# A change to a kernel

A Trainium2 kernel in raw Bass. Each change is traced through the code before it is run; then its result is given, and at the end why.

## The inputs

From the reference program:

~~~python
D_MODEL = 1024
BATCH = 1
SEQ = 512
DEPTH = 1
CHUNK = 64
N_MEM = 256
HEAD_DIM = 64
D_MIX = D_MODEL
FOX_HEADS = D_MIX // 2 // HEAD_DIM
CHK_HEADS = D_MIX // 2 // HEAD_DIM
D_FOX = FOX_HEADS * HEAD_DIM
D_CHK = CHK_HEADS * HEAD_DIM
LEFT_CHUNKS = 8
BAND = (LEFT_CHUNKS + 1) * CHUNK
MAX_REL = 128
N_REL = 2 * MAX_REL + 1
Q_BLOCK = 128
MEM_HEADS = 4
MEM_HEAD_DIM = D_MODEL // MEM_HEADS
D_FF = 4 * D_MODEL
EPS = 1e-6
D_IN = 3 * D_FOX + FOX_HEADS + 3 * D_CHK
D_MIX_2 = D_MODEL
ATT_HEADS = 8
ATT_KV_HEADS = 2
ATT_HEAD_DIM = 64
WINDOW = 128
ATT_BLOCK = 128
GLA_HEADS = 4
GLA_DK = 64
GLA_DV = 128
GLA_GATE_RANK = 16
GLA_TAU = 16.0
GLA_CHUNK = 64
PEER_HEADS = 8
PEER_QDIM = 256
N_KEYS = 128
N_EXPERTS = N_KEYS * N_KEYS
PEER_TOPK = 16
PEER_BLOCK = 128
NORM_EPS = 1e-6
ATT_Q_W = ATT_HEADS * ATT_HEAD_DIM
ATT_KV_W = ATT_KV_HEADS * ATT_HEAD_DIM
GLA_QK_W = GLA_HEADS * GLA_DK
GLA_V_W = GLA_HEADS * GLA_DV
IN_WIDTH = sum(IN_SIZES)
_drawn_inputs = setup_inputs
def setup_inputs(seed=0):
    out = dict(first_inputs(seed))
    for name, value in second_inputs(seed + 1).items():
        if name != "x":
            out[name + "_2"] = value
    return out
def setup_inputs(seed=0):
    import zlib
    import numpy as np
    out = dict(_drawn_inputs(seed))
    spreads = {}
    factors = {'b_ada_2': 6.126,
     'norm1_w_2': 8.0,
     'attn_sinks_2': 8.0,
     'gla_gate_bias_2': 8.0,
     'gla_norm_w_2': 8.0,
     'norm2_w_2': 8.0,
     'peer_wq_2': 7.655,
     'peer_subkeys_2': 7.643,
     'peer_u_2': 8.0,
     'peer_v_2': 7.606,
     'final_norm_w_2': 2.736}
    for name, (base, spread) in spreads.items():
        noise = np.random.default_rng([zlib.crc32(name.encode()), seed]).standard_normal(out[name].shape)
        drawn = base * np.exp(spread * noise) if base else spread * noise
        out[name] = __import__('jax').numpy.asarray(drawn.astype(out[name].dtype))
    for name, factor in factors.items():
        out[name] = (out[name] * factor).astype(out[name].dtype)
    return out
~~~

## The kernel

This version passes the check below. Parts that the changes do not touch are left out, as marked.

~~~python
from contextlib import ExitStack
import numpy as np
import concourse.bass as bass
from concourse import mybir
F32 = mybir.dt.float32
F32R = mybir.dt.float32r
BF16 = mybir.dt.bfloat16
U32 = mybir.dt.uint32
ALU = mybir.AluOpType
ACT = mybir.ActivationFunctionType
AX = mybir.AxisListType
P = 128
TOK = 512
NB = TOK // P
D = 1024
KT = D // P
COLS = 512
HALF = 256
EPS = 1e-6
NEG = -1e30
HEADS = 8
HD = 64
SPAN = 64
MAX_REL = 128
REL_W = TOK + P - 1
MEM = 256
MB = MEM // P
MEM_HEADS = 4
MEM_HD = D // MEM_HEADS
FF_T = 4 * D // P // 2
SWA_HEADS = 8
GLA_HEADS = 4
GLA_DV = 128
GLA_RANK = 16
GLA_TAU = 16.0
GLA_HALVES = [1, 2, 4, 8, 16, 32, 64, 128, 256]
FADE_SWA, FADE_DVE = 5, 6
MASKED_DVE = 6
PEER_HEADS = 8
TOPK = 16
SLOTS = PEER_HEADS * TOPK
N_KEYS = 128
CAND_PARTS = [(0, 1, 16), (1, 1, 8), (2, 2, 5), (4, 4, 3), (8, 8, 1)]
CAND = sum(na * nb for _, na, nb in CAND_PARTS)
assert all(any(a0 <= a < a0 + na and TOPK // (a + 1) <= nb for a0, na, nb in CAND_PARTS) for a in range(TOPK))
RING = 8
TURNS = SLOTS // RING
LAG = 80
TAIL = 64
QUARTERS = 4
W_SLOTS = 3
C_IN, C_OUT, C_MK, C_MV, C_MQ, C_MO, C_FF1, C_FF2, C_IN2, C_OUT2, C_END = (
    0, 12, 16, 20, 24, 28, 32, 40, 64, 74, 76)
G_IN, G_OUT, G_MK, G_MV, G_MQ, G_MO, G_FF1, G_FF2, G_IN2, G_OUT2 = (
    0, 24, 32, 40, 44, 52, 60, 76, 108, 130)
C_ROUND, G_ROUND = 16, FF_T + 2 * NB
C_CHK, G_CHK = C_IN + 6, G_IN + 12
C_GV, G_GV = C_IN2 + 6, G_IN2 + 14
LATE = [(kind, b, i) for kind, b in (("mixed", 0), ("mixed", 1), ("out", 0), ("mixed", 2), ("mixed", 3), ("out", 1)) for i in range(2)]
LATE += [("turn", 0, i) for i in range(2)] + [("query", 0, i) for i in range(8)]
LATE += [("out", b, i) for i in range(2) for b in (2, 3)] + [("query", 0, i) for i in range(8, 16)]
LATE += [("turn", b, i) for b in range(1, NB) for i in range(2)]
LATE += [("query", 1, i) for i in range(16)]
def late(*event):
    return G_OUT2 + LATE.index(event)
(N_MIX, N_Y, N_MEM, N_MEMPRE, N_MEMY, N_FF, N_ATT2, N_PEER) = range(8)
NORMED = [N_MEMPRE, N_FF, N_ATT2, N_PEER]
SCALED = [N_MIX, N_Y, N_MEMPRE, N_MEMY, N_FF, N_ATT2]
STATS = {N_MIX: 0, N_Y: 4, N_MEM: 12, N_MEMPRE: 14, N_FF: 18, N_ATT2: 22, N_PEER: 26}
BLOCKS = {N_MIX: 0, N_Y: 4, N_MEM: 8, N_MEMPRE: 10, N_FF: 14, N_ATT2: 18, N_PEER: 22}
(GC_MIX, GC_Y, GC_MEMKV, GC_MEMPRE, GC_FF, GC_ATT2, GC_PEER) = range(7)
U_FOX, U_CHK, U_MEM, U_SWA, U_END = 0, 32, 64, 80, 112
def unit(u):
    if u < U_CHK:
        return "fox", u // NB, u % NB, (u % NB + 1) * P
    if u < U_MEM:
        return "chk", (u - U_CHK) // NB, u % NB, (u % NB + 1) * P
    if u < U_SWA:
        return "mem", (u - U_MEM) // NB, u % NB, MEM
    return "swa", (u - U_SWA) // NB, u % NB, (P if u % NB == 0 else 2 * P)
def build(nc, A, out):
    ctx = ExitStack()
    with ctx:
        def sb(name, shape, dt=F32):
            return ctx.enter_context(nc.sbuf_tensor(name, shape, dt))
        def sem(name):
            return ctx.enter_context(nc.semaphore(name))
        pair = [ctx.enter_context(nc.psum_tensor(f"bank{2 * i}_{2 * i + 1}", [P, 2 * COLS], F32)) for i in range(4)]
        bank = [pair[i // 2][:, i % 2 * COLS:(i % 2 + 1) * COLS] for i in range(8)]
        X = sb("x_res", [P, NB, D])
        XN = sb("x_norm", [P, NB, D])
        def below(*shapes):
            with ExitStack() as inner:
                return [inner.enter_context(nc.sbuf_tensor(name, shape, dt)) for name, shape, dt in shapes]
        HTH, = below(("h_T_high", [P, KT, TOK], F32R))
        HT = sb("h_T", [P, KT, TOK])
        HTL, = below(("h_T_low", [P, KT, TOK], F32R))
        GATE = sb("gate_rows", [P, 2, D])
        levelmask = sb("level_masks", [P, 8, P])
        FINROW = sb("final_gain_row", [P, D])
        WS, = below(("weights_split", [P, W_SLOTS, KT * COLS], F32R))
        W = sb("weights", [P, W_SLOTS, KT * COLS])
        _, WFL, WFH = below(("mixer_parts", [P, 14848], F32), ("w_forget_low", [P, KT * 72], F32R),
                            ("w_forget_high", [P, KT * 72], F32R))
        FHH, FHL = below(("hidden_high", [P, FF_T, TOK], F32R), ("hidden_low", [P, FF_T, TOK], F32R))
        AREA = sb("area", [P, 16384])
        SCR = sb("scratch", [P, 4096])
        GROW = sb("gain_row", [P, D])
        NWROW = sb("gla_norm_row", [P, COLS])
# ... lines 110 to 134 left out
        def area(lo, n, **dims):
            v = AREA[:, lo:lo + n]
            return v.rearrange("p (a b) -> p a b", **dims) if dims else v
# ... lines 138 to 159 left out
        def query_T(b, i):
            if b == 0:
                return pqT[:, i, :]
            if b < 3:
                return pqT12[:, i, b - 1, :]
            return pqT3a[:, i, :] if i < 4 else pqT3[:, i - 4, :]
# ... lines 166 to 169 left out
        def score_bank(u):
            return bank[(2, 7)[u % 2]] if u < U_CHK or u >= U_SWA else bank[(0, 1, 2, 7)[u % 4]]
        def woven_proj(g):
            return G_CHK <= g < G_OUT or G_GV <= g < G_OUT2
        def proj_bank(g):
            return bank[g % 2] if woven_proj(g) else bank[g % 4]
        def level_scores(n):
            return pair[n % 3].rearrange("p (r c) -> p r c", r=2)[:, :, 0:2 * P]
        def value_bank(b):
            return bank[(6, 7, 4, 5)[b]]
# ... lines 180 to 182 left out
        fade = [atto[:, 2 * i:2 * i + 2, :] for i in range(3)] + [XN[:, 2 * i:2 * i + 2, COLS:D] for i in range(2)]
        fade += [SCR[:, 1024 * i:1024 * (i + 1)].rearrange("p (j t) -> p j t", j=2) for i in range(3)] + [fade[2]]
        masked = SCR[:, 2048:4096].rearrange("p (a b) -> p a b", b=COLS)
        gq2 = HT[:, 0:4, :].rearrange("p (a j) t -> p a j t", a=2)
        gk2 = HT[:, 4:8, :].rearrange("p (a j) t -> p a j t", a=2)
        def scr(lo, n, dt=None, **dims):
            v = SCR[:, lo:lo + n]
            v = v.bitcast(dt) if dt else v
            return v.rearrange("p (a b) -> p a b", **dims) if dims else v
        topv, topi = scr(0, 256, b=TOPK), scr(256, 256, U32, b=TOPK)
        topf, bestv = scr(512, 64, b=TOPK), scr(576, 128, b=TOPK)
        bestp, bestf, eid = scr(704, 32, U32, b=TOPK), scr(736, 32, b=TOPK), scr(768, 32, b=TOPK)
        gates, expert = [scr(lo, 128, b=TOPK) for lo in (800, 1872)], scr(928, 256, U32, b=SLOTS)
        hid, wgt = scr(1184, 128), scr(1312, 128)
        gsum, ginv = scr(1448, 8), scr(1456, 8)
        iota = scr(1480, CAND)
        cand, candl, cande = (scr(1536 + 2 * CAND * i, 2 * CAND, b=CAND) for i in range(3))
        uring = [W[:, 2 - 2 * (k // 4), D * (k % 4):D * (k % 4 + 1)] for k in range(RING)]
        vring = [AREA[:, 2048 + D * k:2048 + D * (k + 1)] for k in range(RING)]
        onehot = [t[:, 0:TOPK * CAND].rearrange("p (k c) -> p k c", c=CAND)
                  for t in (levelmask[:].rearrange("p a b -> p (a b)"), SCR[:, 2048:3072])]
        token, acc, rowsum = [pair[2 - b % 2] for b in range(NB)], pair[2], SCR[:, 3072:4096]
        wdiag = GROW[:, 0:4 * P].rearrange("p (a b) -> p a b", b=P)
        def at_pe(b, r):
            return b < NB - 1 or r < TAIL or r % 2 == 1
        summed = [(b, r) for b in range(NB) for r in range(SLOTS) if at_pe(b, r)]
        def turn_of(b, r):
            return (SLOTS * b + r) // RING
        x_landed = [sem(f"x_landed{b}") for b in range(NB)]
        consts_landed, c_landed, rows_landed = map(sem, ("consts_landed", "c_landed", "rows_landed"))
        row1_landed, row2_landed, row3_landed, mem_landed, sub_landed = map(sem, ("row1_landed", "row2_landed", "row3_landed", "mem_landed", "sub_landed"))
        w_landed = [sem(f"w_landed{i}") for i in range(W_SLOTS)]
        ada_landed = [sem(f"ada_landed{i}") for i in range(3)]
        rel_landed = [sem(f"rel_landed{i}") for i in range(4)]
        u_landed, v_landed = ([sem(f"{t}_landed{i}") for i in range(RING)] for t in "uv")
        out_landed = sem("out_landed")
        w_used, ada_used, masks_ready, c_ready = map(sem, ("w_used", "ada_used", "masks_ready", "c_ready"))
# ... lines 220 to 223 left out
        proj_done, proj_out = sem("proj_done"), sem("proj_out")
# ... lines 225 to 256 left out
        def split_parts(c):
            s = c % W_SLOTS
            return W[:, s, 0:KT * HALF], WS[:, s, KT * HALF:2 * KT * HALF], WS[:, s, 0:KT * HALF]
# ... lines 260 to 263 left out
        def used(c):
            if ends[c]:
                return proj_done, sum(ends[:c + 1])
            return w_used, ends[:c + 1].count(0)
        @block.sync
        def _(sp):
# ... lines 270 to 279 left out
            for c in range(C_END):
# ... lines 281 to 308 left out
                if c == C_FF1 + 8:
                    sp.wait_ge(x_ready, 2 * NB)
                    sp.dma_start(GROW[:], A["gain_rows"][2].partition_broadcast(P)).then_inc(row2_landed, 16)
            sp.wait_ge(proj_done, G_OUT2)
            sp.dma_start(subT, A["subkeys"]).then_inc(sub_landed, 16)
            sp.dma_start(FINROW[:], A["gain_rows"][3].partition_broadcast(P)).then_inc(row3_landed, 16)
            sp.wait_ge(gq_ready, len(GLA_HALVES))
            sp.wait_ge(ga_done, NB * 8)
            sp.dma_start(wq[:, 0, :], A["w_pq"][0]).then_inc(wq_landed, 16)
# ... lines 318 to 325 left out
        def _(pool):
            steps = [0]
            def link(ins):
                steps[0] += 1
                ins.then_inc(pool_step, 1)
                pool.wait_ge(pool_step, steps[0])
            def split(c):
                raw, high, low = split_parts(c)
                pool.wait_ge(w_landed[c % W_SLOTS], 16 * (c // W_SLOTS + 1))
                link(pool.tensor_copy(high, raw))
                pool.tensor_tensor(low, raw, high.bitcast(F32), ALU.subtract).then_inc(w_split, 1)
# ... lines 337 to 359 left out
            for c in by_pool[3:]:
                split(c)
            pool.wait_ge(proj_done, G_OUT2)
            link(pool.memset(levelmask[:], 1.0))
            link(pool.tensor_copy(levelmask[:, 0, :], ident[:]))
            for n, m in enumerate(GLA_HALVES[:7]):
                g = levelmask[:, n + 1, :].rearrange("p (g r) -> p g r", r=2 * m)
                G = P // (2 * m)
# ... lines 368 to 371 left out
            def keys(l):
                pool.wait_ge(fade_out, l + 1)
                if l >= 2:
                    pool.wait_ge(ga_done, NB * l)
                pool.tensor_tensor(gk2[:, l % 2], gkT, fade[l], ALU.mult).then_inc(gk_ready, 1)
            for l in range(len(GLA_HALVES)):
                keys(l)
            pool.wait_ge(y_done, U_END)
            pool.wait_ge(go_ready, NB)
            pool.iota(iota, [[1, CAND]], 0, 0, allow_small_or_imprecise_dtypes=True).then_inc(claimed, 1)
            def up_row(b, r):
                k, turn = r % RING, turn_of(b, r)
                if r % (SLOTS // QUARTERS) == 0:
                    pool.wait_ge(expert_ready, QUARTERS * b + r // (SLOTS // QUARTERS) + 1)
                if turn == 0 and k % 4 == 0:
                    pool.wait_ge(proj_done, late("out", NB - 1, k // 4) + 1)
                if turn > 0:
                    pool.wait_ge(u_free[k], turn)
                index = bass.IndirectOffsetOnAxis(ap=expert[:, b % 2, r:r + 1], axis=0)
                pool.indirect_dma_start(uring[k], None, A["peer_u"], index).then_inc(u_landed[k], 16)
            def down_row(b, r):
                k, turn = r % RING, turn_of(b, r)
                if turn == 0 and k == 0:
                    pool.wait_ge(proj_done, G_OUT2 + len(LATE))
                if turn > 0:
                    pool.wait_ge(v_free[k], turn)
                index = bass.IndirectOffsetOnAxis(ap=expert[:, b % 2, r:r + 1], axis=0)
                pool.indirect_dma_start(vring[k], None, A["peer_v"], index).then_inc(v_landed[k], 16)
            for n in range(NB * SLOTS + LAG):
                if n >= LAG:
                    down_row((n - LAG) // SLOTS, (n - LAG) % SLOTS)
                if n < NB * SLOTS:
                    up_row(n // SLOTS, n % SLOTS)
        @block.scalar
        def _(act):
            steps = [0]
            def link(ins):
                steps[0] += 1
                ins.then_inc(act_step, 1)
                act.wait_ge(act_step, steps[0])
            def root(i, width):
                act.activation(ssq[:, i:i + 1], ssq[:, i:i + 1], ACT.Sqrt, scale=1.0 / width, bias=epsc[:]).then_inc(ss_ready, 1)
            def normed(n, b):
                i = STATS[n] + b
                act.wait_ge(rstd_ready, NB * NORMED.index(n) + b + 1)
                act.activation(XN[:, b, :], X[:, b, :], ACT.Copy, scale=rstd[:, i:i + 1]).then_inc(xn_ready, 1)
            def squares(n, b):
                if n == N_MIX:
                    act.wait_ge(x_landed[b], 16)
                else:
                    done = {N_MEMPRE: 0, N_FF: 1, N_ATT2: 2, N_PEER: 3}[n]
                    act.wait_ge(x_ready, NB * done + b + 1)
                i = STATS[n] + b
                link(act.activation(XN[:, b, :], X[:, b, :], ACT.Square, accum_out=ssq[:, i:i + 1]))
                root(i, D)
            def transposed(n, scale, bias=None):
                for k in range(KT):
                    j = KT * n + k
                    act.wait_ge(tp_done, j + 1)
                    src, high = bank[4 + j % 4][:], HTH[:, k, :]
                    if bias is not None:
                        ins = act.activation(src, src, ACT.Identity, scale=scale[:, k:k + 1], bias=bias[:, k:k + 1])
                    elif scale is not None:
                        ins = act.activation(high, src, ACT.Copy, scale=scale[:, k:k + 1])
                    else:
                        ins = act.copy(high, src)
                    ins.then_inc(scaled, 1)
            def evac(g, dst, rows=P, width=COLS, scale=1.0, lo=0):
                act.wait_ge(proj_done, g + 1)
                src = proj_bank(g)[0:rows, lo:lo + width]
                act.activation(dst, src, ACT.Copy, scale=scale).then_inc(proj_out, 1)
            def evac_post(s, first, following):
                for half in range(2):
                    for b in range(NB):
# ... lines 446 to 450 left out
                        else:
                            src = bank[g % 4][:]
                            act.wait_ge(proj_done, g + 1)
                            link(act.copy(to, src))
                            act.activation(src, src, ACT.Square, accum_out=t).then_inc(proj_out, 1)
# ... lines 456 to 506 left out
            def chunk_projections(u):
                n = u // 2 - 1
                if u % 2 or not 0 <= n < 16:
                    return
                if n < 4:
                    evac(G_CHK + n, cqT[:, n, :], scale=HD ** -0.5)
                elif n < 8:
                    evac(G_CHK + n, ckT[:, n - 4, :])
                elif n % 2:
                    evac(G_CHK + 8 + (n - 9) // 2, cv[:, (n - 9) // 2, :])
# ... lines 517 to 555 left out
            for r in range(2):
                for j in range(FF_T):
                    g = G_FF1 + G_ROUND * r + j
                    act.wait_ge(proj_done, g + 1)
                    link(act.activation(bank[g % 4][:], bank[g % 4][:], ACT.Relu))
                    act.activation(bank[g % 4][:], bank[g % 4][:], ACT.Square).then_inc(squared, 1)
                if r == 0:
                    for i in range(2 * NB):
                        act.wait_ge(proj_done, G_FF2 + i + 1)
                        act.copy(XN[:, i % NB, (i // NB) * COLS:(i // NB + 1) * COLS], bank[i][:]).then_inc(proj_out, 1)
            evac_post(2, G_FF2 + G_ROUND, N_ATT2)
# ... lines 567 to 601 left out
            def gate_projections(u):
                l = (u - U_SWA - 2) // 4
                if (u - U_SWA) % 4 == 2 and 0 <= l < FADE_SWA:
                    faded(l)
                if (u - U_SWA) % 4 == 0 and U_SWA + 4 <= u <= U_SWA + 24:
                    m = (u - U_SWA) // 4 + 1
                    act.wait_ge(proj_done, G_GV + m + 1)
                    src = proj_bank(G_GV + m)[:]
                    if m < NB:
                        act.copy(gv[:, m, :], src).then_inc(proj_out, 1)
                    else:
                        act.activation(gg[:, m - NB, :], src, ACT.Silu).then_inc(proj_out, 1)
            attention(U_SWA, U_END, gate_projections)
            act.wait_ge(pv_done, U_END)
            def gate_row(i):
                for half in range(2):
                    act.wait_ge(gate_done, 2 * i + half + 1)
                    act.copy(GATE[:, i, half * COLS:(half + 1) * COLS], bank[6 + half][:]).then_inc(gate_ready, 1)
            def quadrants(l, b):
                m = GLA_HALVES[l - 1]
                act.wait_ge(ga_masked, (MASKED_DVE - 1) * NB)
                act.wait_ge(ga_done, NB * l + b + 1)
                src = level_scores(NB * l + b).rearrange("p r (h t) -> p r h t", h=2)
                to = attd[:, b, :].rearrange("p (r h t) -> p r h t", r=2, h=2)
                for lo in range(0, P, 2 * m):
                    ins = act.copy(to[lo:lo + m, :, :, lo + m:lo + 2 * m], src[lo:lo + m, :, :, lo + m:lo + 2 * m])
                ins.then_inc(ga_copied, 1)
            def cross(i):
                act.wait_ge(ga_done, NB * 8 + i + 1)
                act.copy(atto[:, i, :].rearrange("p (r c) -> p r c", r=2), level_scores(i)).then_inc(ga_out, 1)
            def go_square(b):
                act.wait_ge(go_done, b + 1)
                act.activation(masked[:, b, :], value_bank(b)[:], ACT.Square).then_inc(go_sq, 1)
            def go_root(b):
                act.wait_ge(go_ss, b + 1)
                act.activation(ssy[:, b, :], ssy[:, b, :], ACT.Sqrt, scale=1.0 / GLA_DV, bias=epsc[:]).then_inc(go_rms, 1)
# ... lines 638 to 658 left out
            for b in (2, 3):
                go_square(b)
                go_root(b)
            def evac_late(kind, b, part=None):
                for i in part or range(16 if kind == "query" else 2):
                    g = late(kind, b, i)
                    half = slice(i * COLS, (i + 1) * COLS)
                    if kind == "mixed":
                        evac(g, HT[:, 4 * i:4 * i + 4, b * P:(b + 1) * P])
                    elif kind == "out":
                        evac(g, XN[:, b, half])
                    elif kind == "query":
                        if b == 0:
                            evac(g, query_T(b, i), width=P)
                        else:
                            act.wait_ge(proj_done, g + 1)
                            act.copy(query_T(NB - 1, i), bank[g % 4][:, 2 * P:3 * P])
                            act.copy(pqT12[:, i, :, :], bank[g % 4][:, 0:2 * P].rearrange("p (b t) -> p b t", b=2)).then_inc(proj_out, 1)
                    else:
                        act.wait_ge(proj_done, g + 1)
                        for j in range(4):
                            k = 4 * i + j
                            ins = act.activation(HT[:, k, b * P:(b + 1) * P], bank[g % 4][:, j * P:(j + 1) * P], ACT.Identity,
                                                 scale=scol[:, 1, k:k + 1], bias=mod[:, 24 + k:25 + k])
                        ins.then_inc(proj_out, 1)
            def exponentials(b, q):
                act.wait_ge(gate_in, QUARTERS * b + q + 1)
                g = gates[b % 2][:, 2 * q:2 * q + 2, :]
                act.activation(g, g, ACT.Exp).then_inc(gate_exp, 1)
            def gelus(b, h):
                act.wait_ge(hid_ready, PEER_HEADS * b + h + 1)
                t = hid[:, TOPK * h:TOPK * (h + 1)]
                act.activation(t, t, ACT.Gelu).then_inc(hid_gelu, 1)
            def diagonals(b, g):
                for r in range(RING * g, RING * (g + 1)):
                    if not at_pe(b, r):
                        continue
                    n = summed.index((b, r))
                    if r % TOPK <= 1:
                        act.wait_ge(wgt_ready, PEER_HEADS * b + r // TOPK + 1)
                    if n >= 4:
                        act.wait_ge(v_free[summed[n - 4][1] % RING], turn_of(*summed[n - 4]) + 1)
                    act.activation(wdiag[:, n % 4, :], ident[:], ACT.Copy, scale=wgt[:, r:r + 1]).then_inc(wdiag_ready, 1)
            def sum_out(b):
                act.wait_ge(v_free[RING - 1], turn_of(b, SLOTS - 1) + 1)
                if b > 0:
                    act.wait_ge(fin_x, b)
                for half in range(2):
                    act.copy(rowsum[:, half * COLS:(half + 1) * COLS], bank[half][:]).then_inc(acc_out, 1)
            def final_squares(b):
                act.wait_ge(fin_x, b + 1)
                i = 30 + b
                link(act.activation(rowsum, X[:, b, :], ACT.Square, accum_out=ssq[:, i:i + 1]))
                act.activation(ssq[:, i:i + 1], ssq[:, i:i + 1], ACT.Sqrt, scale=1.0 / D, bias=epsc[:]).then_inc(fin_rms, 1)
# ... lines 713 to 717 left out
            evac_late("turn", 0)
            evac_late("query", 0, range(8))
            squares(N_PEER, 1)
            normed(N_PEER, 1)
            for i in range(2):
                for b in (2, 3):
                    evac(late("out", b, i), XN[:, b, i * COLS:(i + 1) * COLS])
            evac_late("query", 0, range(8, 16))
            for i in (2, 3):
                squares(N_PEER, i)
            evac_late("turn", 1)
            for i in (2, 3):
                normed(N_PEER, i)
            for i in (2, 3):
                evac_late("turn", i)
            evac_late("query", 1, range(4))
            exponentials(0, 0)
            exponentials(0, 1)
            evac_late("query", 1, range(4, 12))
            gelus(0, 0)
            gelus(0, 1)
            evac_late("query", 1, range(12, 16))
            exponentials(0, 2)
            exponentials(0, 3)
            gelus(0, 2)
            gelus(0, 3)
            for b in range(NB):
                for g in range(TURNS):
                    if g % 2 and g < 8:
                        gelus(b, g // 2 + 4)
                    elif g % 2 and b + 1 < NB:
                        gelus(b + 1, g // 2 - 4)
                    if b > 0 and g == 3:
                        final_squares(b - 1)
                    if b + 1 < NB and g in (4, 7, 10, 13):
                        exponentials(b + 1, (g - 4) // 3)
                    diagonals(b, g)
                if b + 1 < NB:
                    sum_out(b)
            final_squares(NB - 1)
        @block.tensor
        def _(pe):
            def transposes(n, src, blocks):
                for k in range(KT):
                    j = KT * n + k
                    if j >= 4:
                        pe.wait_ge(ht_ready, j - 3)
                    for b in range(blocks):
                        ins = pe.transpose(bank[4 + j % 4][:, b * P:(b + 1) * P], src[:, b, k * P:(k + 1) * P], ident[:])
                    ins.then_inc(tp_done, 1)
            def begin(g, at=None):
                if g >= 4:
                    pe.wait_ge(proj_out, g - 1 if woven_proj(g) else g - 3)
                return proj_bank(g) if at is None else bank[at]
            def arrived(c):
                if c in by_vector:
                    pe.wait_ge(w_split_v, by_vector.index(c) + 1)
                else:
                    pe.wait_ge(w_split, by_pool.index(c) + 1)
                return split_parts(c)[1:]
            def three(ps, lhs, rhs, start, stop):
                pe.matmul(ps, lhs[0], rhs[0], start=start, stop=False)
                pe.matmul(ps, lhs[0], rhs[1], start=False, stop=False)
                return pe.matmul(ps, lhs[1], rhs[0], start=False, stop=stop)
            def tile_T(c, g, x, lo, m, width, wait=None):
                w, ps = arrived(c), begin(g)
                for k in range(KT):
                    if wait is not None:
                        pe.wait_ge(ht_ready, wait + k + 1)
                    ins = three(ps[0:m, 0:width], [t[:, k * HALF + lo:k * HALF + lo + m] for t in w],
                                [t[:, k, 0:width] for t in x], k == 0, k == KT - 1)
                ins.then_inc(proj_done, 1)
            def tiles_T(c, g, x, n, width, wait=None):
                for j in range(n):
                    tile_T(c + j // 2, g + j, x, j % 2 * P, P, width, wait if j == 0 else None)
            def tiles_tok(c, g, x, blocks, by_block=False):
                order = [(half, b) for half in range(2) for b in range(blocks)]
                for half, b in sorted(order, key=lambda hb: hb[1]) if by_block else order:
                    tok_half(c, g, x, b, half, blocks)
            def tok_half(c, g, x, b, half, blocks):
                w = arrived(c + half)
                ps = begin(g + b) if half == 0 else proj_bank(g + b)
                for k in range(KT):
                    ins = three(ps[:, half * HALF:(half + 1) * HALF], [t[:, k, b * P:(b + 1) * P] for t in x],
                                [t[:, k * HALF:(k + 1) * HALF] for t in w], k == 0, k == KT - 1)
                if half == 1:
                    ins.then_inc(proj_done, 1)
                elif b == blocks - 1:
                    ins.then_inc(w_used, 1)
            def plain_tok(c, x, b, ps):
                pe.wait_ge(w_landed[c % W_SLOTS], 16 * (c // W_SLOTS + 1))
                for k in range(KT):
                    ins = pe.matmul(ps, x[:, k, b * P:(b + 1) * P], W[:, c % W_SLOTS, k * COLS:(k + 1) * COLS],
                                    start=(k == 0), stop=(k == KT - 1))
                return ins
            def attention(lo, hi, woven=None):
                def scores(u):
# ... lines 815 to 839 left out
                    ins.then_inc(sc_done, 1)
                def turn(u):
                    n = unit(u)[3]
                    pe.wait_ge(p_ready, u + 1)
                    if u - 2 >= lo:
                        pe.wait_ge(pt_ready, u - 1)
                    for j in range(n // P):
                        ins = pe.transpose(bank[3 + u % 2][:, j * P:(j + 1) * P], prob[:, u % 4, j * P:(j + 1) * P], ident[:])
                    ins.then_inc(pt_done, 1)
# ... lines 849 to 886 left out
            def chunk_projections(u):
                n = (u - 1) // 2
                if u % 2 and n < 8:
                    tile_T(C_CHK + n // 2, G_CHK + n, h, n % 2 * P, P, TOK)
                elif u % 2 and n < 16:
                    tok_half(C_CHK + 4, G_CHK + 8, h, (n - 8) // 2, n % 2, NB)
                elif u == U_CHK:
                    pe.wait_ge(proj_out, G_OUT)
# ... lines 895 to 905 left out
            def plain_half(c):
                pe.wait_ge(w_landed[c % W_SLOTS], 16 * (c // W_SLOTS + 1))
                return W[:, c % W_SLOTS, 0:KT * HALF]
            for j in range(8):
                w, ps = plain_half(C_MK + j // 2), begin(G_MK + j)[:, 0:MEM]
                for k in range(KT):
# ... lines 912 to 914 left out
                    ins = pe.matmul(ps, w[:, at:at + P], memT[:, k, :], start=(k == 0), stop=(k == KT - 1))
                ins.then_inc(proj_done, 1)
            for i in range(4):
                w, half = plain_half(C_MV + i), i % 2
                for b in range(MB):
# ... lines 920 to 924 left out
                    if half == 1:
                        ins.then_inc(proj_done, 1)
                if half == 0:
                    ins.then_inc(w_used, 1)
# ... lines 929 to 940 left out
            for r in range(2):
# ... lines 942 to 944 left out
                for n in range(2):
# ... lines 946 to 948 left out
                    for i, b in order:
# ... lines 950 to 957 left out
                        if i == 3:
                            ins.then_inc(proj_done, 1)
                        elif b == NB - 1:
                            ins.then_inc(w_used, 1)
# ... lines 962 to 966 left out
            for b in range(NB):
                w, ps = arrived(c + 2), begin(g + 5 + b)
                for k in range(KT):
                    ins = three(ps[:, 0:HALF], [t[:, k, b * P:(b + 1) * P] for t in h], [t[:, k * HALF:(k + 1) * HALF] for t in w],
                                k == 0, k == KT - 1)
                ins.then_inc(proj_done, 1)
            tiles_T(c + 3, g + 9, h, 4, TOK)
            tile_T(c + 5, g + 13, h, 0, GLA_RANK, TOK)
# ... lines 975 to 980 left out
            def gate_projections(u):
                m = (u - U_SWA - 1) // 2 + 4
                if (u - U_SWA) % 2 and m < 16:
                    tok_half(C_GV + 2 * (m // 8), G_GV + NB * (m // 8), h, m % 8 // 2, m % 2, NB)
            pe.wait_ge(z_log, 1)
            attention(U_SWA, U_END, gate_projections)
            def part(k, q, ki, qi, h):
                r = slice((h % 2) * HD, (h % 2 + 1) * HD)
                return k[r, h // 2, ki * P:(ki + 1) * P], q[r, h // 2, qi * P:(qi + 1) * P]
            def gate_row(i):
                pe.wait_ge(diag_ready, i + 1)
                if i == 1:
                    pe.wait_ge(gate_ready, 2)
                for half in range(2):
                    pe.matmul(bank[6 + half][:], ones[:], diag[i][:, half * COLS:(half + 1) * COLS],
                              start=True, stop=True).then_inc(gate_done, 1)
            def level_free(n):
                l, b = n // NB, n % NB
                if l == 0:
                    pe.wait_ge(ga_out, b + 1)
                elif l < MASKED_DVE:
                    pe.wait_ge(ga_masked, (l - 1) * NB + b + 1)
                else:
                    pe.wait_ge(ga_copied, (l - MASKED_DVE) * NB + b + 1)
            pe.wait_ge(proj_out, G_OUT2)
            pe.wait_ge(y_done, U_END)
            for n in range(8 * NB):
# ... lines 1008 to 1037 left out
            def mixed_values(b):
                for h in range(GLA_HEADS):
                    for j in range(b + 1):
                        a = attd[:, b, :] if j == b else atto[:, crossing.index((j, b)), :]
                        at = 2 * (h % 2) + h // 2
                        ins = pe.matmul(value_bank(b)[:, h * P:(h + 1) * P], a[:, at * P:(at + 1) * P],
                                        gv[:, j, h * GLA_DV:(h + 1) * GLA_DV], start=(j == 0), stop=(j == b))
                ins.then_inc(go_done, 1)
# ... lines 1046 to 1058 left out
            def key_scores(b, q):
                pe.wait_ge(sub_landed, 16)
                pe.wait_ge(proj_out, late("query", min(b, 1), 4 * q + 3) + 1)
                if QUARTERS * b + q >= 2:
                    pe.wait_ge(top_done, QUARTERS * b + q - 1)
                for s in range(4):
                    ins = pe.matmul(bank[6 + q % 2][:, s * P:(s + 1) * P], query_T(b, 4 * q + s), subT[:, 4 * q + s, :],
                                    start=True, stop=True)
                ins.then_inc(sub_done, 1)
            def token_rows(b):
                for k in range(KT):
                    ins = pe.transpose(token[b][:, k * P:(k + 1) * P], HT[:, k, b * P:(b + 1) * P], ident[:])
                ins.then_inc(token_ready, 1)
            def add_rows(b):
                def turn(n, rows, first=False, last=False):
                    done = summed.index((b, rows[0]))
                    for i, r in enumerate(rows):
                        pe.wait_ge(wdiag_ready, n * len(rows) + (done + i + 1))
                        pe.wait_ge(v_landed[r % RING], n * 16 + 16 * (turn_of(b, r) + 1))
                        for half in range(2):
                            ins = pe.matmul(bank[half][:], wdiag[:, (done + i) % 4, :], vring[r % RING][:, half * COLS:(half + 1) * COLS],
                                            start=(first and i == 0), stop=(last and i == len(rows) - 1))
                        ins.then_inc(v_free[r % RING], 1)
                def turns(g, h):
                    with pe.Fori(0, h - g) as it:
                        turn(it, [r for r in range(RING * g, RING * (g + 1)) if at_pe(b, r)])
                def whole(g, **ends):
                    turn(0, [r for r in range(RING * g, RING * (g + 1)) if at_pe(b, r)], **ends)
# ... lines 1087 to 1143 left out
        def _(dve):
            steps = [0]
            def link(ins):
                steps[0] += 1
                ins.then_inc(dve_step, 1)
                dve.wait_ge(dve_step, steps[0])
            def reciprocal_root(n, b):
                i = STATS[n] + b
                dve.wait_ge(ss_ready, i + 1)
                dve.reciprocal(rstd[:, i:i + 1], ssq[:, i:i + 1]).then_inc(rstd_ready, 1)
            def normed(n):
                for b in range(NB):
                    i = STATS[n] + b
                    dve.wait_ge(ss_ready, i + 1)
                    link(dve.reciprocal(rstd[:, i:i + 1], ssq[:, i:i + 1]))
                    dve.tensor_scalar(XN[:, b, :], X[:, b, :], rstd[:, i:i + 1], None, ALU.mult).then_inc(xn_ready, 1)
            def split(*cs):
                for c in cs:
                    raw, high, low = split_parts(c)
                    dve.wait_ge(w_landed[c % W_SLOTS], 16 * (c // W_SLOTS + 1))
                    link(dve.tensor_copy(high, raw))
                    dve.tensor_tensor(low, raw, high.bitcast(F32), ALU.subtract).then_inc(w_split_v, 1)
            def split_T(n, scale=None):
                for k in range(KT):
                    dve.wait_ge(scaled, KT * SCALED.index(n) + k + 1)
                    src, high, low = bank[4 + k % 4][:], HTH[:, k, :], HTL[:, k, :]
                    if n == N_ATT2:
                        link(dve.tensor_copy(high, src))
                    if scale is None:
                        ins = dve.tensor_tensor(low, src, high.bitcast(F32), ALU.subtract)
                    else:
                        ins = dve.scalar_tensor_tensor(out=low, in0=src, scalar=scale[:, k:k + 1], in1=high.bitcast(F32),
                                                       op0=ALU.mult, op1=ALU.subtract)
                    ins.then_inc(ht_ready, 1)
            def add_rounds(n, b):
                to = XN[:, b, n * COLS:(n + 1) * COLS]
                dve.wait_ge(proj_done, G_FF2 + G_ROUND + NB * n + b + 1)
                dve.tensor_tensor(to, to, bank[NB * n + b][:], ALU.add).then_inc(ff_added, 1)
            def add_post(s, landed, value, following):
# ... lines 1183 to 1194 left out
            def head_decays(h):
                dve.tensor_scalar(cposh[h % 2][0:72, :], cpos[0:72, :], headsel[0:72, h:h + 1], None, ALU.mult)
                dve.tensor_scalar(cnegh[h % 2][0:72, :], cneg[0:72, :], headsel[0:72, h:h + 1], None, ALU.mult).then_inc(head_ready, 1)
# ... lines 1198 to 1236 left out
            def modulate(r):
                dve.wait_ge(ada_landed[r % 3], 16 * (r // 3 + 1))
                dve.tensor_tensor_reduce(out=ada[:, r % 3, :], in0=ada[:, r % 3, :], in1=crow, scale=1.0, scalar=0.0,
                                         op0=ALU.mult, op1=ALU.add, accum_out=mod[:, r:r + 1]).then_inc(ada_used, 1)
# ... lines 1241 to 1259 left out
            def chunk_splits(u):
                if u == 7 or u == 17:
                    split(C_CHK + (3 if u == 7 else 5))
# ... lines 1263 to 1321 left out
            def fading(l):
                m = GLA_HALVES[l]
                src = decay.rearrange("p j (g r) -> p j g r", r=2 * m)
                dst = fade[l].rearrange("p j (g r) -> p j g r", r=2 * m)
                for j in range(2):
                    ins = dve.tensor_tensor(dst[:, j], src[:, j], src[:, j, :, m - 1:m].broadcast_to(src[:, j].shape), ALU.subtract)
                ins.then_inc(fade_in, 1)
            def queries(l):
                dve.wait_ge(fade_out, l + 1)
                if l >= 2:
                    dve.wait_ge(ga_done, NB * l)
                dve.tensor_tensor(gq2[:, l % 2], gqT, fade[l], ALU.mult).then_inc(gq_ready, 1)
            def gate_rows(u):
# ... lines 1335 to 1337 left out
                if u in (U_SWA + 29, U_SWA + 31):
                    dve.wait_ge(proj_done, G_OUT2)
                    queries((u - U_SWA - 29) // 2)
                if u in (U_SWA + 20, U_SWA + 27):
# ... lines 1342 to 1381 left out
            def add_mixed(b):
                dve.wait_ge(proj_out, late("out", b, 1) + 1)
                link(dve.tensor_tensor(XN[:, b, :], XN[:, b, :], GATE[:, 0, :], ALU.mult))
                dve.tensor_tensor(X[:, b, :], X[:, b, :], XN[:, b, :], ALU.add).then_inc(x_ready, 1)
# ... lines 1386 to 1388 left out
            def best_half(vals, pos, src, rest, n):
                for i in range(n):
                    ins = dve.max(vals[:, i, 0:8], src(i))
                link(ins)
                for i in range(n):
                    dve.max_index(pos[:, i, 0:8], vals[:, i, 0:8], src(i))
                    ins = dve.match_replace(rest[:, i, :], vals[:, i, 0:8], src(i), -3e38)
                return ins
            def other_half(vals, pos, rest, n):
                for i in range(n):
                    ins = dve.max(vals[:, i, 8:16], rest[:, i, :])
                link(ins)
                for i in range(n):
                    ins = dve.max_index(pos[:, i, 8:16], vals[:, i, 8:16], rest[:, i, :])
                return ins
# ... lines 1404 to 1418 left out
            halves_i = topf.rearrange("p (h s) k -> p s h k", s=2)
            def pick(b, q, step):
                ls, hs = slice(4 * q, 4 * q + 4), slice(2 * q, 2 * q + 2)
                if step == 0:
                    dve.wait_ge(sub_done, QUARTERS * b + q + 1)
                    link(best_half(topv[:, ls, :], topi[:, ls, :], lambda i: bank[6 + q % 2][:, i * P:(i + 1) * P], left, 4))
                elif step == 1:
                    other_half(topv[:, ls, :], topi[:, ls, :], left, 4).then_inc(top_done, 1)
                    dve.wait_ge(top_done, QUARTERS * b + q + 1)
                elif step == 2:
                    sums(cand, halves_v[:, 0, hs], halves_v[:, 1, hs])
                    link(dve.tensor_copy(topf, topi[:, ls, :]))
                    link(dve.tensor_scalar(halves_i[:, 0], halves_i[:, 0], float(N_KEYS), None, ALU.mult))
                    link(sums(cande, halves_i[:, 0], halves_i[:, 1]))
                    link(best_half(bestv[:, hs, :], bestp, lambda i: cand[:, i, :], candl, 2))
                    link(other_half(bestv[:, hs, :], bestp, candl, 2))
                    link(dve.tensor_copy(bestf, bestp))
                else:
                    if b >= 2:
                        last = (SLOTS // QUARTERS) * (q + 1) - 1
                        dve.wait_ge(v_free[last % RING], turn_of(b - 2, last) + 1)
                    shape = [P, TOPK, CAND]
                    for i in range(2):
                        ins = dve.tensor_tensor(onehot[i], iota[:, None, :].broadcast_to(shape),
                                                bestf[:, i, :, None].broadcast_to(shape), ALU.is_equal)
                    link(ins)
                    for i in range(2):
                        ins = dve.tensor_tensor(onehot[i], onehot[i], cande[:, i, None, :].broadcast_to(shape), ALU.mult)
                    link(ins)
                    for i in range(2):
                        ins = dve.tensor_reduce(eid[:, i, :], onehot[i], AX.X, ALU.add)
                    link(ins)
                    dve.tensor_copy(expert[:, b % 2, 2 * TOPK * q:2 * TOPK * (q + 1)].rearrange("p (h k) -> p h k", k=TOPK),
                                    eid).then_inc(expert_ready, 1)
                    dve.tensor_tensor(gates[b % 2][:, hs], bestv[:, hs], bestv[:, hs, 0:1].broadcast_to([P, 2, TOPK]), ALU.subtract).then_inc(gate_in, 1)
            def hidden(b, r):
                k, turn = r % RING, turn_of(b, r)
                dve.wait_ge(u_landed[k], 16 * (turn + 1))
                dve.tensor_tensor_reduce(out=uring[k], in0=uring[k], in1=token[b][:], scale=1.0, scalar=0.0,
                                         op0=ALU.mult, op1=ALU.add, accum_out=hid[:, r:r + 1]).then_inc(u_free[k], 1)
            def head_done(b, h):
                dve.wait_ge(u_free[RING - 1], turn_of(b, TOPK * h + TOPK - 1) + 1)
                dve.sem_inc(hid_ready, 1)
            def normalise(b, q):
                dve.wait_ge(gate_exp, QUARTERS * b + q + 1)
                g = gates[b % 2][:, 2 * q:2 * q + 2, :]
                link(dve.tensor_reduce(gsum[:, 0:2], g, AX.X, ALU.add))
                link(dve.reciprocal(ginv[:, 0:2], gsum[:, 0:2]))
                dve.tensor_tensor(g, g, ginv[:, 0:2, None].broadcast_to([P, 2, TOPK]), ALU.mult)
            def weights(b, h):
                dve.wait_ge(hid_gelu, PEER_HEADS * b + h + 1)
                if b > 0:
                    dve.wait_ge(wdiag_ready, SLOTS * (b - 1) + TOPK * (h + 1))
                cols = slice(TOPK * h, TOPK * (h + 1))
                dve.tensor_tensor(wgt[:, cols], hid[:, cols], gates[b % 2][:, h, :], ALU.mult).then_inc(wgt_ready, 1)
            def weighted(r, before, last):
                b, k = NB - 1, r % RING
                dve.wait_ge(v_landed[k], 16 * (turn_of(b, r) + 1))
                if before is not None:
                    dve.wait_ge(v_free[before % RING], turn_of(b, before) + 1)
                dve.scalar_tensor_tensor(out=rowsum if last else acc[:], in0=vring[k], scalar=wgt[:, r:r + 1],
                                         in1=acc[:], op0=ALU.mult, op1=ALU.add).then_inc(v_free[k], 1)
            def add_experts(b):
                if b + 1 < NB:
                    dve.wait_ge(acc_out, 2 * b + 2)
                else:
                    for r in (SLOTS - 2, SLOTS - 1):
                        dve.wait_ge(v_free[r % RING], turn_of(b, r) + 1)
                    link(dve.tensor_tensor(rowsum, rowsum, pair[0][:], ALU.add))
                link(dve.tensor_tensor(rowsum, rowsum, GATE[:, 1, :], ALU.mult))
                dve.tensor_tensor(X[:, b, :], X[:, b, :], rowsum, ALU.add).then_inc(fin_x, 1)
            def final_norm(b):
                dve.wait_ge(row3_landed, 16)
                dve.wait_ge(fin_rms, b + 1)
                link(dve.reciprocal(rstd[:, 30 + b:31 + b], ssq[:, 30 + b:31 + b]))
                dve.scalar_tensor_tensor(out=X[:, b, :], in0=X[:, b, :], scalar=rstd[:, 30 + b:31 + b], in1=FINROW[:],
                                         op0=ALU.mult, op1=ALU.mult).then_inc(fin_ready, 1)
            dve.wait_ge(claimed, 1)
            def between(b, r):
                if b == 0:
                    if r == 0:
                        for step in range(4):
                            pick(0, 1, step)
                        add_mixed(2)
                        add_mixed(3)
                    if r == 10:
                        reciprocal_root(N_PEER, 2)
                        reciprocal_root(N_PEER, 3)
                    if r in (16, 20, 24, 30):
                        pick(0, 2, (16, 20, 24, 30).index(r))
                    if r in (40, 46, 52, 58):
                        pick(0, 3, (40, 46, 52, 58).index(r))
                    if r in (56, 60, 84, 86):
                        normalise(0, (56, 60, 84, 86).index(r))
                    if r in (78, 80, 88, 90):
                        weights(0, (78, 80, 88, 90).index(r))
                else:
                    if r in (4, 10, 15, 20):
                        pick(b, 2, (4, 10, 15, 20).index(r))
                    if r in (26, 32, 37, 42):
                        pick(b, 3, (26, 32, 37, 42).index(r))
                    if r in (22, 46, 70):
                        normalise(b, (22, 46, 70).index(r) + 1)
                    if r in (2, 18):
                        weights(b - 1, r // 16 + 6)
                    if r == 1:
                        head_done(b - 1, PEER_HEADS - 1)
                    if r == 96:
                        add_experts(b - 1)
                    if r == 116:
                        final_norm(b - 1)
                if r % TOPK == 1 and r > 1:
                    head_done(b, r // TOPK - 1)
                h = (r - 34) // TOPK
                if r % TOPK == 2 and 0 <= h and (b > 0 or h >= 4):
                    weights(b, h)
                if b + 1 < NB:
                    if r in (88, 94, 99, 104):
                        pick(b + 1, 0, (88, 94, 99, 104).index(r))
                    if r in (110, 116, 120, 125):
                        pick(b + 1, 1, (110, 116, 120, 125).index(r))
                    if r == 124:
                        normalise(b + 1, 0)
                elif r == 120:
                    link(dve.memset(acc[:], 0.0))
            dve.wait_ge(claimed, 1)
            for step in range(4):
                pick(0, 0, step)
# ... lines 1547 to 1558 left out
def pack(w, cols=HALF):
    k, n = w.shape
    return w.reshape(k // D, KT, P, n // cols, cols).transpose(3, 0, 2, 1, 4).reshape(-1, P, KT * cols)
def column(v, width=P):
    return v.reshape(-1, width).T
# ... lines 1564 to 1603 left out
def kernel(**inputs):
# ... lines 1605 to 1608 left out
    for name, a in layouts({k: np.asarray(v) for k, v in inputs.items()}).items():
        a = np.ascontiguousarray(a)
        arrays[f"in_{name}"] = a
        args[name] = nc.dram_tensor(f"in_{name}", a.shape, mybir.dt.from_np(a.dtype), kind="ExternalInput").ap()
    out = nc.dram_tensor("out", (NB, P, D), F32, kind="ExternalOutput").ap()
# ... lines 1614 to 1617 left out
~~~

## The check

Each version is built for the chip and then run in the instruction-level simulator with its race detector on. The run must end, and the outputs must be finite and agree with the reference within bounds. A version can fail by a data race, a semaphore race, a deadlock, NaN or inf, wrong values, a read of memory that it has not written, or a refusal by the build. The simulator fills memory that was never written with NaN and refuses most reads of bytes that still belong to an earlier tile.

## Change 1, to the kernel above

~~~diff
--- before.py
+++ after.py
@@ -45,7 +45,7 @@
 assert all(any(a0 <= a < a0 + na and TOPK // (a + 1) <= nb for a0, na, nb in CAND_PARTS) for a in range(TOPK))
 RING = 8
 TURNS = SLOTS // RING
-LAG = 80
+LAG = 64
 TAIL = 64
 QUARTERS = 4
 W_SLOTS = 3
@@ -198,7 +198,7 @@
         iota = scr(1480, CAND)
         cand, candl, cande = (scr(1536 + 2 * CAND * i, 2 * CAND, b=CAND) for i in range(3))
         uring = [W[:, 2 - 2 * (k // 4), D * (k % 4):D * (k % 4 + 1)] for k in range(RING)]
-        vring = [AREA[:, 2048 + D * k:2048 + D * (k + 1)] for k in range(RING)]
+        vring = [AREA[:, lo:lo + D] for lo in (1536, 2560, 4096, 5120, 6144, 7168, 8192, 9216)]
         onehot = [t[:, 0:TOPK * CAND].rearrange("p (k c) -> p k c", c=CAND)
                   for t in (levelmask[:].rearrange("p a b -> p (a b)"), SCR[:, 2048:3072])]
         token, acc, rowsum = [pair[2 - b % 2] for b in range(NB)], pair[2], SCR[:, 3072:4096]
@@ -391,8 +391,8 @@
                 pool.indirect_dma_start(uring[k], None, A["peer_u"], index).then_inc(u_landed[k], 16)
             def down_row(b, r):
                 k, turn = r % RING, turn_of(b, r)
-                if turn == 0 and k == 0:
-                    pool.wait_ge(proj_done, G_OUT2 + len(LATE))
+                if turn == 0 and k in (0, 2, 6):
+                    pool.wait_ge(proj_done, late("query", 1, (3, 7, 11)[(0, 2, 6).index(k)]) + 1)
                 if turn > 0:
                     pool.wait_ge(v_free[k], turn)
                 index = bass.IndirectOffsetOnAxis(ap=expert[:, b % 2, r:r + 1], axis=0)
@@ -733,24 +733,26 @@
             evac_late("query", 1, range(4))
             exponentials(0, 0)
             exponentials(0, 1)
-            evac_late("query", 1, range(4, 12))
+            evac_late("query", 1, range(4, 10))
             gelus(0, 0)
             gelus(0, 1)
-            evac_late("query", 1, range(12, 16))
+            evac_late("query", 1, range(10, 14))
+            gelus(0, 2)
+            gelus(0, 3)
+            evac_late("query", 1, range(14, 16))
             exponentials(0, 2)
             exponentials(0, 3)
-            gelus(0, 2)
-            gelus(0, 3)
             for b in range(NB):
                 for g in range(TURNS):
-                    if g % 2 and g < 8:
-                        gelus(b, g // 2 + 4)
-                    elif g % 2 and b + 1 < NB:
-                        gelus(b + 1, g // 2 - 4)
+                    h = (g + 5) // 2
+                    if g % 2 and h < PEER_HEADS and (b > 0 or h >= 4):
+                        gelus(b, h)
+                    elif g % 2 and h >= PEER_HEADS and b + 1 < NB:
+                        gelus(b + 1, h - PEER_HEADS)
                     if b > 0 and g == 3:
                         final_squares(b - 1)
-                    if b + 1 < NB and g in (4, 7, 10, 13):
-                        exponentials(b + 1, (g - 4) // 3)
+                    if b + 1 < NB and g in (5, 8, 11, 14):
+                        exponentials(b + 1, (g - 5) // 3)
                     diagonals(b, g)
                 if b + 1 < NB:
                     sum_out(b)
@@ -1504,14 +1506,14 @@
                     if r == 10:
                         reciprocal_root(N_PEER, 2)
                         reciprocal_root(N_PEER, 3)
-                    if r in (16, 20, 24, 30):
-                        pick(0, 2, (16, 20, 24, 30).index(r))
-                    if r in (40, 46, 52, 58):
-                        pick(0, 3, (40, 46, 52, 58).index(r))
-                    if r in (56, 60, 84, 86):
-                        normalise(0, (56, 60, 84, 86).index(r))
-                    if r in (78, 80, 88, 90):
-                        weights(0, (78, 80, 88, 90).index(r))
+                    if r in (24, 30, 36, 42):
+                        pick(0, 2, (24, 30, 36, 42).index(r))
+                    if r in (56, 64, 68, 74):
+                        pick(0, 3, (56, 64, 68, 74).index(r))
+                    if r in (48, 50, 80, 82):
+                        normalise(0, (48, 50, 80, 82).index(r))
+                    if r in (62, 63, 70, 71):
+                        weights(0, (62, 63, 70, 71).index(r))
                 else:
                     if r in (4, 10, 15, 20):
                         pick(b, 2, (4, 10, 15, 20).index(r))
@@ -1523,9 +1525,9 @@
                         weights(b - 1, r // 16 + 6)
                     if r == 1:
                         head_done(b - 1, PEER_HEADS - 1)
-                    if r == 96:
+                    if r == 84:
                         add_experts(b - 1)
-                    if r == 116:
+                    if r == 106:
                         final_norm(b - 1)
                 if r % TOPK == 1 and r > 1:
                     head_done(b, r // TOPK - 1)
~~~

### Trace

1. Hunks in order.
   - `LAG` 80 to 64: Pool's distance between `up_row` and `down_row`.
   - `vring`: eight AREA rows now start at 1536, 2560, 4096, 5120, 6144, 7168, 8192, 9216.
   - `down_row`: the single `proj_done` wait becomes three, at k = 0, 2, 6.
   - Scalar: query evacuations split 4-9, 10-13, 14-15 around `gelus(0, 0..3)`; in-loop gelus and exponentials shift (`hid_gelu`, `gate_exp`).
   - Vector: block 0's `pick`, `normalise`, `weights` rows move.
   - Vector: `add_experts` 96 to 84, `final_norm` 116 to 106 (`acc_out`, `fin_x`, `fin_rms`).

2. vring geometry. Each row is 1024 words: 1536-2560, 2560-3584, then 4096-10240 in six rows. They are mutually disjoint and end below 16384. Newly covered is 1536-2048; released is 3584-4096. PE reads 512-column halves and Vector's `weighted` the whole row, both through `vring[k]`, so names and shapes agree.

3. Who else uses 1536-2048 and the bytes covered earlier than before? The definitions of `wq`, `pqT3`, `pqT3a` and `subT` are left out. The printed parts constrain them: `query_T` splits block 3 into four tiles in `pqT3a` and twelve in `pqT3`, that is 512 and 1536 words. The three waits name queries 3, 7 and 11, boundaries of four-query groups, and the row starts fall on 4096 and 8192. This fits four query-weight chunks of 4096 words each, with the twelve tiles below 1536, but it is inference. No printed line contradicts it.

4. The waits. `late("query", 1, i)` occupies the last sixteen entries of `LATE`, so the three values are cumulative `proj_done` counts 12, 8 and 4 groups short of the end. The first eight `down_row` calls go in order r = 0..7: k=1 is issued after k=0's wait, k=3..5 after k=2's, k=7 after k=6's. The increment sits on the last matmul of a group, and the Trainium skill's tensor-engine page states matmuls complete in program order, so earlier groups' reads are finished. Later turns wait on `v_free[k]`.

5. Can these waits hang block 0? Query 11 needs `begin` with `proj_out` through query 7, which Scalar evacuates in `range(4, 10)` before any gelu. Pool reaches k=6 at n=70, with rows 0..69 already issued. It closes.

6. Scalar's prelude. `gelus(0, 1)` needs `head_done(0, 1)` at Vector row 33; `gelus(0, 3)` needs row 65. Queries 10 and up are evacuated after row 33, so PE's query 14 waits for row 33. Vector before row 33 meets `pick(0, 2)` step 0 at row 24, needing `key_scores(0, 2)`. Is that call before query 14 in PE's stream? Its place is in left-out lines, so this remains unseen; its own printed waits (`sub_landed`, query 0 group 11, `top_done` 1) are met early.
   - `pick(0, 3)` at 56 comes after `gelus(0, 2)` at 49, by which time 10-13 can be evacuated and query 15 started.

7. Block 0 order on Vector. `normalise(0, 0)` at 48 and `(0, 1)` at 50 need exponentials already ahead of the gelus; `gate_in` 2 comes from `pick(0, 1)` at r=0. `weights(0, 0)` at 62 and 1 at 63 use quarter 0; 2 and 3 at 70, 71 use quarter 1. `gelus(0, 3)` waits only for row 65, before 71. Linked pick steps at 56 and 64 stand between. Exponentials 2 and 3 need `gate_in` 4, set at row 74, and serve `normalise` at 80 and 82; `weights(0, 4)` follows at 98. Every producer precedes its consumer.
   - `expert_ready` 3 comes at row 42 for up-row 64, 4 at row 74 for up-row 96.

8. The gelu loop. `h = (g + 5) // 2` gives g=1:3, 3:4, 5:5, 7:6, 9:7, 11:8, 13:9, 15:10. For b=0, h=3 is skipped since the prelude did 0..3. Block b+1 gets heads 0, 1, 2 at g=11, 13, 15 and head 3 at its own g=1. Each head is issued once and in order, so the cumulative `hid_ready` waits match.

9. Does a gelu wait close a cycle with the shorter LAG? `gelus(b, h)` at g=2h-5 needs Vector row 16h+17. Pool issues that up row after down row 16h-47, which needs `v_free` of row 16h-55, turn 2h-7. Scalar has issued diagonals through 2h-6. Example h=5, g=5: row 97, down row 33, freed by row 25 in turn 3. For h=10, g=15: row 49 of the next block, down row 113, freed by row 105 in turn 13. It closes with the same spare turns as before.

10. Exponentials at g=5, 8, 11, 14 need pick step 3 at rows 104, 125, then 20 and 42 of the next block. Down rows are 40, 61, 84, 106; freed rows 32, 53, 76, 98 lie in turns 4, 6, 9, 12, each below its g. The tightest is g=5 against turn 4, whose diagonals are already out. `normalise(b+1, 0)` at 124 and the others at 22, 46, 70 follow these.

11. Could PE's `key_scores(b + 1, 2)` block, waiting on `pick(b+1, 0)` step 1 at row 94? If it stands before turn X, Pool can reach up row 8X+71, so X must be at least 3; for `q` = 3, row 116 asks X of 6. The place inside `add_rows` is left out, so no failure is established.

12. `add_experts(b-1)` at row 84 waits `acc_out` 2b. `sum_out(b-1)` needs the last down row, n=191, up row 63, and Scalar's last earlier wait is row 49. Then `gelus(b, 3)` at g=1 wants row 65 and serves `weights(b, 3)` at 82. At g=3 Scalar waits row 81, then `final_squares` waits row 84: down row 20, freed by row 12 in turn 1. `final_norm` at 106 follows with `weights(b, 4)` at 98 already fed by that g=3 gelu. No cycle appears.
   - `rowsum` words 3072-4096 are clear of `onehot[1]`, ending at 2048+864=2912.

13. The last block. The final up row is n=511, preceded by down row 63. With TAIL 64, row 64, the first Vector-summed row, is issued at n=512, after all up rows. Thus no up row waits on a Vector `weighted` release, even if those releases start after the hidden loop.
   - `wgt` reuse still waits `wdiag_ready`, and `expert` reuse still waits `v_free`.

14. Weighing. No printed line yields a race or cycle. The riskiest new access is the early expert write into AREA at 1536 and above, closed by the grouped `proj_done` waits if the chunks lie as inferred. The second risk is PE's unseen placement of `key_scores(0, 2)`, which would be a deadlock. The consistency of LAG with every shifted row points to a pass.

Verdict before the run: it passes the check (chance of passing: 77 in 100).

### Result

The version deadlocked.

~~~text
DeadlockException: Deadlock detected!
simulate(): machine quiescent with 29 timeline(s) still parked — deadlock:
  core 0 I-15185: parked on SemWait { wait: SyncWait { sync_type: semaphore, id: 218, ant_name: Some("wdiag_ready"), wait_mode: sem_ge_imm, wait_value: Some(1), wait_reg: None }, receive_overhead_ns: 12 }
  core 0 I-18695: parked on SemWait { wait: SyncWait { sync_type: semaphore, id: 122, ant_name: Some("u_landed0"), wait_mode: sem_ge_imm, wait_value: Some(160), wait_reg: None }, receive_overhead_ns: 7 }
  core 0 I-341: parked on SemWait { wait: SyncWait { sync_type: semaphore, id: 221, ant_name: Some("fin_ready"), wait_mode: sem_ge_imm, wait_value: Some(1), wait_reg: None }, receive_overhead_ns: 0 }
[cut]
~~~

## Trying a fix

One timeline is parked on `u_landed0` at 160: `hidden(0, 72)`, turn 9. Another is parked on `wdiag_ready` at 1, the tensor engine's first expert row. Before up row 72, Pool issues down row 8, now at n = 72 with `LAG` 64, and that waits for `v_free[0]` at 1. The release needs the first `diagonals(0, 0)`. Scalar stands before it in `exponentials(0, 3)`, whose `gate_in` 4 comes from `pick(0, 3)` step 3, moved by the change from row 58 to 74. The cycle closes. With `LAG` 64, only rows 0 to 71 can pass before any diagonal, so all that Scalar's prelude needs must come before `hidden(0, 72)`. `gelus(0, 3)` and all four `weights` rows fit; only row 74 does not. Moving that step to 70 keeps Scalar's order and the shorter lag.

~~~diff
--- before.py
+++ after.py
@@ -1509,6 +1509,6 @@
                     if r in (24, 30, 36, 42):
                         pick(0, 2, (24, 30, 36, 42).index(r))
-                    if r in (56, 64, 68, 74):
-                        pick(0, 3, (56, 64, 68, 74).index(r))
+                    if r in (56, 64, 68, 70):
+                        pick(0, 3, (56, 64, 68, 70).index(r))
                     if r in (48, 50, 80, 82):
                         normalise(0, (48, 50, 80, 82).index(r))
~~~

Row 70 needs no down row beyond 6, so `gate_in` 4 arrives, Scalar leaves its prelude and row 0 gets its diagonal. Step 2 at 68 still precedes step 3, and `weights(0, 2)` in row 70 touches another quarter of `gates`. The remaining risk is what the deadlock hid: the left-out places of later `key_scores` calls, and the moved `vring` bytes against the query tiles. Neither shows a printed fault, so a pass is likely. Chance of passing: 84 in 100.

The patched version passed the check.

The run confirms that the moved step clears the hang and that no second fault follows in block 0 or later; the patched version was not run on a chip. It cures the fault, since the wait is now met before any slot must be freed, and adds no wait. It gives up only row 74's place. Calling `exponentials(0, 3)` after `diagonals(0, 0)` is another place to mend: eight more freed slots would let up rows through 79 issue.

## Why change 1 failed

The deciding rule is in the code: each queue runs in order, so a wait placed ahead of the work that frees a slot must not depend on a row issued after that slot's reuse. Before the change `LAG = 80` let up rows through 87 issue before any reuse, and every row that Scalar's prelude needed lay below that. A chip would hang too; the Trainium skill's hang guide lists unsatisfiable waits as a cause.

The trace in hindsight. Step 7 went wrong. It noted "Exponentials 2 and 3 need `gate_in` 4, set at row 74" and ended "Every producer precedes its consumer", comparing rows within Vector only. It assumed that Vector can reach row 74 while Scalar stands in the prelude.

Step 9 had the needed arithmetic, an up row against the down row 64 earlier and a freed slot, but applied it only to waits inside the turn loop, where `diagonals` already run. `LAG = 64`, `RING = 8` and the order in `for n in range(NB * SLOTS + LAG)` were all printed, so the same count could be made for the prelude.

Step 14 ranked the unseen `key_scores` placement as the deadlock risk and took the shifted rows as consistent. Its sentence "No printed line yields a race or cycle" was false, since the waits of this ring are all in printed lines. The patched version passes without touching that placement.

To carry over. When the lag between two streams on one queue is shortened, compute the last row issuable before the first slot reuse (here LAG + RING - 1 = 71), and check that every wait placed ahead of the first slot-freeing work needs no later row.
